# Two-layer transformer with windowed and full attention, gated mixer, feed-forward networks

A Trainium2 kernel in Tile, and a series of changes to it. Each change is traced through the code, then its result is given.

`run` drives two layers over 1024 tokens in eight 128-row tiles: `mixer1` and `ffn1`, then `mixer2` and `ffn2`. Most matrix products on the tensor engine use operands split into a rounded high part and a remainder, and `mm3` sums three products in PSUM; the scalar and vector engines evacuate PSUM, and together with GpSimd they normalise and split. SBUF tiles come from tags with fixed slot counts: 17 of `U`, 11 of `W` for split weights, 3 of `R` for raw weights and 4 of `H` for transposed activations, with PSUM tiles under the tags D, M, F and S. Tile inserts the semaphores and hands a slot on once every access to its former tile is done, so each phase must find its slots in the order of first writes. Intermediate residuals pass through DRAM tiles such as `x2d` and `x3d`.

## The inputs

The reference program's inputs, by name, type and shape:

~~~text
x: float32 [1, 1024, 1024]
c: float32 [1, 1024]
w_ada: float32 [1, 1024, 6144]
b_ada: float32 [1, 6144]
pre_mix_g: float32 [1, 1024]
w_in: float32 [1, 1024, 2824]
ml_conv_w: float32 [1, 4, 1024]
ml_conv_b: float32 [1, 1024]
ml_i_b: float32 [1, 4]
ml_f_b: float32 [1, 4]
ml_norm_g: float32 [1, 4, 128]
attn_sinks: float32 [1, 8]
attn_norm_g: float32 [1, 512]
w_out: float32 [1, 1024, 1024]
post_mix_g: float32 [1, 1024]
pre_ffn_g: float32 [1, 1024]
w_up: float32 [1, 1024, 5632]
ffn_conv_w: float32 [1, 3, 5632]
ffn_conv_b: float32 [1, 5632]
w_down: float32 [1, 2816, 1024]
post_ffn_g: float32 [1, 1024]
norm1_g_2: float32 [1, 1024]
w_in_2: float32 [1, 1024, 1280]
q_norm_g_2: float32 [1, 64]
k_norm_g_2: float32 [1, 64]
pool_w_2: float32 [1, 4, 128, 128]
pool_b_2: float32 [1, 4, 128]
pool_scale_2: float32 [1, 512]
w_out_2: float32 [1, 1024, 1024]
norm2_g_2: float32 [1, 1024]
w_gate_2: float32 [1, 1024, 2816]
w_up_2: float32 [1, 1024, 2816]
w_down_2: float32 [1, 2816, 1024]
~~~

## The kernel

This version passes the check below. Parts that the changes do not touch are left out, as marked.

~~~python
import math
from contextlib import ExitStack
import numpy as np
import concourse.bass as bass
import concourse.tile as tile
from concourse import mybir
F32 = mybir.dt.float32
F32R = mybir.dt.float32r
AF = mybir.ActivationFunctionType
ALU = mybir.AluOpType
AX = mybir.AxisListType
P = 128
D = 1024
S = 1024
NT = S // P
KD = D // P
FF = 2816
NP = FF // P
SLOT = 1056
NU, NW, NR = 17, 11, 3
EPS = 1e-6
NEG = -1e30
PRM = {"mlw": (0, 32), "mlb": (32, 8), "ffw": (40, 132), "ffb": (172, 44), "ang": (216, 4), "plb": (220, 4), "pls": (224, 4), "c": (228, 8), "gb": (236, 2)}
NPRM = 238
CST = {}
# ... lines 26 to 29 left out
NCST = _o
WINDOWS = (2, 4, 8, 16)
class Net:
    def __init__(self, tc, io):
        self.tc, self.nc, self.io = tc, tc.nc, io
        self.ctx = ExitStack()
        e = self.ctx.enter_context
        self.cp = e(tc.tile_pool(name="cp", bufs=1))
        self.hp = e(tc.tile_pool(name="hp", bufs=4))
        self.up = e(tc.tile_pool(name="up", bufs=NU))
        self.sp = e(tc.tile_pool(name="sp", bufs=4))
        self.ps = None
        self.dp = e(tc.tile_pool(name="dp", bufs=1, space=bass.MemoryType.DRAM))
        self.n_hi = 0
        self.uid = 0
    def nm(self, s):
        self.uid += 1
        return f"{s}_{self.uid}"
    def U(self, dt=F32, name="u"):
        return self.up.tile([P, SLOT], dt, tag="U", name=self.nm(name))
    def W(self, dt=F32, name="w"):
        return self.up.tile([P, SLOT], dt, tag="W", name=self.nm(name), bufs=NW)
    def R(self, name="r"):
        return self.up.tile([P, SLOT], F32, tag="R", name=self.nm(name), bufs=NR)
    def H(self, dt=F32R):
        return self.hp.tile([P, KD, 512], dt, tag="H", name=self.nm("h"))
    def Dps(self):
        return self.ps.tile([P, 1024], F32, tag="D", name=self.nm("d"), bufs=self.banks[0])
    def Mps(self):
        return self.ps.tile([P, 512], F32, tag="M", name=self.nm("m"), bufs=self.banks[1])
    def Fps(self):
        return self.ps.tile([P, 512], F32, tag="F", name=self.nm("f"), bufs=self.banks[2])
    def Sps(self):
        return self.ps.tile([P, 512], F32, tag="S", name=self.nm("s"), bufs=self.banks[3])
    def psum(self, d, m, f, s=0):
        if self.ps is not None:
            self.ps_ctx.close()
        self.ps_ctx = ExitStack()
        self.banks = (d, m, f, s)
        self.ps = self.ps_ctx.enter_context(self.tc.tile_pool(name=self.nm("ps"), bufs=1, space=bass.MemoryType.PSUM, reuse_waits="tile"))
    def small(self, n, name="s"):
        return self.sp.tile([P, n], F32, tag=f"s{n}", name=self.nm(name), bufs=12 if n <= 4 else 4)
    def split(self, hi, lo, src, eng=None):
        nc = self.nc
        if eng is None:
            eng = "act" if self.n_hi % 2 else "pool"
            self.n_hi += 1
        if eng == "act":
            nc.scalar.activation(hi, src, AF.Copy)
        elif eng == "dve":
            nc.vector.tensor_copy(hi, src)
        else:
            nc.gpsimd.tensor_scalar(hi, src, 1.0, 0.0, op0=ALU.mult, op1=ALU.add)
        nc.vector.tensor_tensor(lo, src, hi.bitcast(F32), op=ALU.subtract)
    def mm3(self, out, a, b, start, stop):
        nc = self.nc
        nc.tensor.matmul(out, a[0], b[0], start=start, stop=False)
        nc.tensor.matmul(out, a[0], b[1], start=False, stop=False)
        nc.tensor.matmul(out, a[1], b[0], start=False, stop=stop)
    def weights(self, items):
        self.w_items, self.w_raw, self.w_split, self.w_at = items, [], [], 0
    def w_load(self, upto):
        while len(self.w_raw) < min(upto, len(self.w_items)):
            ap = self.w_items[len(self.w_raw)]
            t = self.R("raw")
            self.nc.sync.dma_start(out=t[:, 0:ap.shape[1]], in_=ap)
            self.w_raw.append(t[:, 0:ap.shape[1]])
    def w_prep(self, upto):
        self.w_load(upto)
        while len(self.w_split) < min(upto, len(self.w_items)) and len(self.w_split) not in self.w_H:
            raw = self.w_raw[len(self.w_split)]
            n = raw.shape[1]
            hi, lo = self.W(F32R, "hi"), self.W(F32R, "lo")
            self.split(hi[:, 0:n], lo[:, 0:n], raw)
            self.w_split.append((hi[:, 0:n], lo[:, 0:n]))
    def w_next(self, ahead, raw_ahead=2):
        i = self.w_at
        self.w_at += 1
        self.w_prep(i + 1 + ahead)
        self.w_load(i + 1 + ahead + raw_ahead)
        return self.w_split[i]
    def rstd(self, ss, n, scale=1.0 / D, eps=EPS):
        r = self.small(n, "rstd")
        self.nc.gpsimd.tensor_scalar(r, ss, scale, eps, op0=ALU.mult, op1=ALU.add)
        self.nc.gpsimd.tensor_tensor(r, r, self.neghalf[:, 0:n], op=ALU.pow)
        return r
    def sumsq(self, src):
        ss = self.small(1, "ss")
        self.nc.scalar.activation(self.junk, src, AF.Square, accum_out=ss)
        return ss
    def to_hT(self, h, hT, n):
        nc = self.nc
        half, o = n // 4, (n % 4) * P
        hi, lo = hT[0][half], hT[1][half]
        for b in range(2):
            pt = self.Mps()
            for k in range(4):
                nc.tensor.transpose(pt[:, k * P:(k + 1) * P], h[:, (4 * b + k) * P:(4 * b + k + 1) * P], self.ident)
            ptv = pt.rearrange("p (k t) -> p k t", k=4)
            a, c = hi[:, 4 * b:4 * b + 4, o:o + P], lo[:, 4 * b:4 * b + 4, o:o + P]
            nc.scalar.activation(a, ptv, AF.Copy)
            nc.vector.tensor_tensor(c, ptv, a.bitcast(F32), op=ALU.subtract)
    def new_hT(self):
        hT = ([None, None], [None, None])
        return hT
    def hT_alloc(self, hT, half):
        hT[0][half] = self.H()
        hT[1][half] = self.H()
    def st(self, hT, n, k):
        o = (n % 4) * P
        return hT[0][n // 4][:, k, o:o + P], hT[1][n // 4][:, k, o:o + P]
    def mv(self, hT, half, k):
        return hT[0][half][:, k, :], hT[1][half][:, k, :]
    def form_a(self, hT, w):
        d = self.Dps()
        for half in range(2):
            for k in range(KD):
                ws = tuple(x[:, k * P:(k + 1) * P] for x in w)
                self.mm3(d[:, half * 512:(half + 1) * 512], ws, self.mv(hT, half, k), k == 0, k == KD - 1)
        return d
    def form_b(self, out, hT, n, w, per):
        N = out.shape[1]
        for k in range(KD):
            t, j = w[k // per], k % per
            self.mm3(out, self.st(hT, n, k), tuple(x[:, j * N:(j + 1) * N] for x in t), k == 0, k == KD - 1)
    def bvec(self, ap, n=1024, slot=None):
        t = (slot or self.U)(name="bv")
        self.nc.sync.dma_start(out=t[:, 0:n], in_=ap.partition_broadcast(P))
        return t[:, 0:n]
    def mod_acc(self, j):
        nc = self.nc
        acc = self.U(name="acc")[:, 0:1024]
        nc.gpsimd.memset(acc, 0.0)
        nc.sync.dma_start(out=acc[0:1], in_=self.io["b_ada"][j * D:(j + 1) * D].unsqueeze(0))
        return acc
    def mod_k(self, acc, j, k, slot):
        w = slot(name="ada")[:, 0:1024]
        self.nc.sync.dma_start(out=w, in_=self.io["w_ada"][k * P:(k + 1) * P, j * D:(j + 1) * D])
        self.nc.vector.scalar_tensor_tensor(acc, w, self.cact[:, k:k + 1], acc, op0=ALU.mult, op1=ALU.add)
# ... lines 169 to 208 left out
    def step(self, gen, n=1):
        for _ in range(n):
            next(gen, None)
    def mod_row(self, j, slot=None):
        return self.bvec(self.modr[j, :], slot=slot)
    def weights_in_H(self):
        hi, lo = self.H(), self.H()
        out = []
        for i in range(4):
            self.w_load(self.w_at + 3)
            raw = self.w_raw[self.w_at]
            self.w_split.append(None)
            self.w_at += 1
            a, b = (x[:, 2 * i:2 * i + 2, :].rearrange("p a b -> p (a b)") for x in (hi, lo))
            self.split(a, b, raw)
            out.append((a, b))
        return out
    def run(self):
        nc, tc, io = self.nc, self.tc, self.io
        cst = self.cp.tile([P, NCST], F32, name="cst")
        prm = self.cp.tile([P, NPRM], F32, name="prm")
# ... lines 230 to 232 left out
        C = lambda n: cst[:, CST[n][0]:CST[n][0] + CST[n][1]]
        R = lambda n: prm[:, PRM[n][0]:PRM[n][0] + PRM[n][1]]
        self.C, self.prm_of = C, R
        self.ident, self.ones = C("ident"), C("ones")
        self.neghalf = self.cp.tile([P, 16], F32, name="neghalf")
        nc.gpsimd.memset(self.neghalf, -0.5)
        self.junk = self.cp.tile([P, 1024], mybir.dt.bfloat16, name="junk")
        self.modr = self.dp.tile([6, D], F32, name="modr")
        self.vmd = self.dp.tile([NT, P, 512], F32, name="vmd")
        self.ogd = self.dp.tile([NT, P, 512], F32, name="ogd")
        self.oad = self.dp.tile([NT, P, 512], F32, name="oad")
        self.x1d = self.dp.tile([S, D], F32, name="x1d")
        self.x2d = self.dp.tile([S, D], F32, name="x2d")
        self.x3d = self.dp.tile([S, D], F32, name="x3d")
# ... lines 247 to 272 left out
    def start(self):
        nc, io = self.nc, self.io
        c = self.prm_of("c")
        self.cact = self.cp.tile([P, 8], F32, name="cact")
# ... lines 277 to 280 left out
        def load_x(n):
            x = self.U(name="x")
            nc.sync.dma_start(out=x[:, 0:1024], in_=io["x"][n * P:(n + 1) * P, :])
            xs.append(x[:, 0:1024])
            rs.append(self.rstd(self.sumsq(xs[n]), 1))
# ... lines 286 to 295 left out
        def norm(n):
            if n % 4 == 0:
                self.hT_alloc(hT, n // 4)
            nc.vector.scalar_tensor_tensor(xs[n], xs[n], rs[n], Gs, op0=ALU.mult, op1=ALU.mult)
            if n:
                nc.gpsimd.tensor_tensor(xs[n], xs[n], sh, op=ALU.add)
            else:
                nc.vector.tensor_tensor(xs[n], xs[n], shp, op=ALU.add)
                nc.scalar.activation(sh, shp, AF.Copy)
            self.to_hT(xs[n], hT, n)
        self.mods = self.mod_steps()
        norm(0)
        norm(1)
        wv = [self.w_next(0) for _ in range(4)]
        for n in range(NT):
            vp = self.Fps()
            self.form_b(vp, hT, n, wv, 2)
            v = self.U(name="v")[:, 0:512]
            nc.scalar.activation(v, vp, AF.Copy)
            nc.sync.dma_start(out=self.vmd[n], in_=v)
            if n + 2 < NT:
# ... lines 317 to 320 left out
    def mixer1(self, hT):
# ... lines 322 to 326 left out
        sinkb = self.cp.tile([P, 8], F32, name="sinkb")
        nc.sync.dma_start(out=sinkb, in_=io["attn_sinks"].partition_broadcast(P))
        nsink = self.cp.tile([P, 8], F32, name="nsink")
        nc.vector.tensor_scalar(nsink, sinkb, -1.0, None, op0=ALU.mult)
        mkr = self.cp.tile([P, 640], F32R, name="mkr")
        nc.vector.tensor_copy(mkr[:, 0:128], self.ident)
# ... lines 333 to 336 left out
        def rope1(a, b, src, n):
            G = src.shape[1]
            s4 = src.rearrange("p g (e d) -> p g e d", e=2)
            a4 = a.rearrange("p g (e d) -> p g e d", e=2)
            b4 = b.rearrange("p g (e d) -> p g e d", e=2)
            nc.vector.tensor_tensor(a4, s4, cos1[:, n, :].unsqueeze(1).unsqueeze(1).broadcast_to([P, G, 2, 32]), op=ALU.mult)
            nc.vector.tensor_tensor(b4[:, :, 0, :], s4[:, :, 1, :], nsin1[:, n, :].unsqueeze(1).broadcast_to([P, G, 32]), op=ALU.mult)
            nc.vector.tensor_tensor(b4[:, :, 1, :], s4[:, :, 0, :], sin1[:, n, :].unsqueeze(1).broadcast_to([P, G, 32]), op=ALU.mult)
            nc.gpsimd.tensor_tensor(a, a, b, op=ALU.add)
        wkv = [self.w_next(1) for _ in range(2)]
        kT = [self.U(F32R, "kT")[:, 0:1024] for _ in range(4)]
        vs = [self.U(F32R, "vs")[:, 0:1024].rearrange("p (n g e d) -> p n g e d", n=4, g=2, e=2) for _ in range(2)]
        for n in range(NT):
            kp = self.Fps()[:, 0:264]
            self.form_b(kp, hT, n, wkv, 4)
            t = self.U(name="kr")
            a, b = (t[:, i * 128:i * 128 + 128].rearrange("p (g d) -> p g d", g=2) for i in range(2))
            rope1(a, b, kp[:, 0:128].rearrange("p (g d) -> p g d", g=2), n)
            v = vs[n // 4][:, n % 4]
            kv = kp[:, 128:256].rearrange("p (g d) -> p g d", g=2)
            nc.scalar.activation(v[:, :, 0, :], kv, AF.Copy)
            nc.vector.tensor_tensor(v[:, :, 1, :], kv, v[:, :, 0, :].bitcast(F32), op=ALU.subtract)
            nc.scalar.copy(gt[:, :, 4 * n:4 * n + 4], kp[:, 256:264].rearrange("p (e h) -> p e h", e=2))
            self.k_stack(a, kT, n)
            self.step(self.mods, 2 if n < 2 else 1)
        self.psum(0, 3, 2, 3)
        wq = [self.w_next(0) for _ in range(4)]
        rat = self.cp.tile([P, 8], F32, name="rat")
        oT = {}
        def q_proj(n):
            qp = self.Fps()
            self.form_b(qp, hT, n, wq, 2)
            t = self.U(name="qr")
            a, b = (t[:, i * 512:i * 512 + 512].rearrange("p (g d) -> p g d", g=8) for i in range(2))
            rope1(a, b, qp.rearrange("p (g d) -> p g d", g=8), n)
            return self.q_stack(a)
        def scores(n, g, qT):
            lo = max(n - 1, 0)
            mk = maskr[1 if n else 0]
            p4 = self.U(name="p4")[:, 0:1024].rearrange("p (h k) -> p h k", h=4)
            mx, den, es = self.small(4, "mx"), self.small(4, "den"), self.small(4, "es")
            hs = slice(4 * g, 4 * g + 4)
            for pr in range(2):
                sp = self.Sps().rearrange("p (i k) -> p i k", i=2)
                for j in range(2):
                    i = 2 * pr + j
                    nc.tensor.matmul(sp[:, j], identr, mk, start=True, stop=False)
                    for e in range(2):
                        nc.tensor.matmul(sp[:, j], qT[:, 4 * g + i, :], kT[2 * g + e][:, lo * P:lo * P + 256], start=False, stop=(e == 1))
                mp = mx[:, 2 * pr:2 * pr + 2]
                nc.vector.reduce_max(mp, sp, axis=AX.X)
                nc.vector.scalar_tensor_tensor(mp, mp, -0.125, nsink[:, 4 * g + 2 * pr:4 * g + 2 * pr + 2], op0=ALU.mult, op1=ALU.min)
                for j in range(2):
                    i = 2 * pr + j
                    nc.scalar.activation(p4[:, i], sp[:, j], AF.Exp, bias=mx[:, i:i + 1], scale=0.125, accum_out=den[:, i:i + 1])
            nc.vector.tensor_tensor(es, sinkb[:, hs], mx, op=ALU.add)
            nc.scalar.activation(es, es, AF.Exp)
            nc.vector.tensor_tensor(den, den, es, op=ALU.add)
            nc.vector.reciprocal(den, den)
            nc.gpsimd.tensor_tensor(p4, p4, den.unsqueeze(2).broadcast_to([P, 4, 256]), op=ALU.mult)
            return p4
        def values(n, g, p4):
            lo = max(n - 1, 0)
            ov = self.Mps()
            for pr in range(2):
# ... lines 402 to 405 left out
                pt = self.U(F32R, "pt")[:, 0:1024].rearrange("p (e kb i q) -> p e kb i q", e=2, kb=2, i=2)
                nc.scalar.activation(pt[:, 0], tp, AF.Copy)
                nc.vector.tensor_tensor(pt[:, 1], tp, pt[:, 0].bitcast(F32), op=ALU.subtract)
                for kb in range(2):
                    for e in range(2):
                        vk = vs[(lo + kb) // 4][:, (lo + kb) % 4, g].rearrange("p e d -> p (e d)")
                        nc.tensor.matmul(ov[:, pr * 256:pr * 256 + 256], vk, pt[:, e, kb].rearrange("p i q -> p (i q)"),
                                         start=(kb == 0 and e == 0), stop=(kb == 1 and e == 1))
            if g == 0:
                oT[n] = self.U(name="oT")
            o = oT[n][:, 0:512].rearrange("p (j t) -> p j t", j=4)
            self.o_sum(o[:, 2 * g:2 * g + 2], ov)
            if g == 1:
                sq = oT[n][:, 512:1024].rearrange("p (j t) -> p j t", j=4)
                nc.scalar.activation(sq, o, AF.Square)
                mp = self.Mps()
                for j in range(4):
                    nc.tensor.matmul(mp[:, 0:1], sq[:, j], self.ones[:, 0:1], start=(j == 0), stop=(j == 3))
                nc.scalar.copy(rat[:, n:n + 1], mp[:, 0:1])
                nc.gpsimd.tensor_tensor(o, o, R("ang").unsqueeze(2).broadcast_to([P, 4, P]), op=ALU.mult)
                nc.sync.dma_start(out=self.oad[n], in_=oT.pop(n)[:, 0:512])
        jobs = [(n, g) for n in range(NT) for g in range(2)]
        qT, p4s = {}, {}
        done = [0, 0]
        def tick():
            if done[0] < len(jobs):
                n, g = jobs[done[0]]
                p4s[n, g] = scores(n, g, qT[n])
                done[0] += 1
            if done[1] + 2 < done[0] or (done[0] == len(jobs) and done[1] < len(jobs)):
                values(*jobs[done[1]], p4s.pop(jobs[done[1]]))
                done[1] += 1
# ... lines 438 to 446 left out
        def o_proj(n, w):
            op = self.Fps()
            self.form_b(op, hT, n, w, 2)
            og = self.U(name="og")[:, 0:512]
            nc.scalar.activation(og, op, AF.Tanh, scale=0.5)
            nc.vector.scalar_tensor_tensor(og, og, 1.0, hg, op0=ALU.add, op1=ALU.mult)
            nc.sync.dma_start(out=self.ogd[n], in_=og)
# ... lines 454 to 461 left out
        wh = self.cp.tile([P, 40], F32, name="wh")
        nc.vector.tensor_scalar(wh, self.prm[:, 0:40], 0.5, None, op0=ALU.mult)
        taps = wh[:, 0:32].rearrange("p (m j) -> p m j", j=4)
        QK = {}
# ... lines 466 to 489 left out
        def at_part(n):
# ... lines 491 to 493 left out
            ao = self.W(F32R, "ao")[:, 0:1024].rearrange("p (e j t) -> p e j t", e=2, j=4)
            self.split(ao[:, 0], ao[:, 1], oa, "act")
            y = ys[n] = self.U(name="y")[:, 0:1024]
            for half in range(2):
                hs = slice(half * 512, half * 512 + 512)
                ps = self.Fps()
                for j in range(4):
                    self.mm3(ps, (ao[:, 0, j], ao[:, 1, j]), tuple(x[:, hs] for x in wat[j]), j == 0, j == 3)
                nc.scalar.activation(y[:, hs], ps, AF.Copy, scale=rat[:, n:n + 1])
        def ml_prep(n):
            hn = ml.pop(n)
            m = self.Mps()
            for h in range(4):
                nc.tensor.transpose(m[:, h * P:(h + 1) * P], hn[:, h * P:(h + 1) * P], self.ident)
            ho = hos[n] = self.U(F32R, "ho")[:, 0:1024].rearrange("p (e j t) -> p e j t", e=2, j=4)
            mv = m.rearrange("p (j t) -> p j t", j=4)
            nc.scalar.activation(ho[:, 0], mv, AF.Copy)
            nc.vector.tensor_tensor(ho[:, 1], mv, ho[:, 0].bitcast(F32), op=ALU.subtract)
        def ml_part(n):
            ho, y = hos.pop(n), ys[n]
            xr = self.W(name="xr")[:, 0:1024]
            nc.sync.dma_start(out=xr, in_=io["x"][n * P:(n + 1) * P, :])
            for half in range(2):
# ... lines 517 to 520 left out
                nc.vector.tensor_tensor(y[:, hs], y[:, hs], ps, op=ALU.add)
            r = self.rstd(self.sumsq(y), 1)
            nc.vector.scalar_tensor_tensor(y, y, r, G1, op0=ALU.mult, op1=ALU.mult)
            nc.vector.tensor_tensor(xr, xr, y, op=ALU.add)
            nc.sync.dma_start(out=self.x1d[n * P:(n + 1) * P, :], in_=xr)
            r = self.rstd(self.sumsq(xr), 1)
            nc.vector.scalar_tensor_tensor(y, xr, r, Gs2, op0=ALU.mult, op1=ALU.mult)
            nc.gpsimd.tensor_tensor(y, y, sh2, op=ALU.add)
        def tr(n):
            if n % 4 == 0:
                self.hT_alloc(h2T, n // 4)
            self.to_hT(ys.pop(n), h2T, n)
        for t in range(NT + 3):
            if t >= 3:
# ... lines 535 to 539 left out
            if 1 <= t <= NT:
                ml[t - 1] = self.ml_mid(t - 1, gates, q_of, state.pop(t - 1), st)
            if t == 2:
                o_proj(6, wo)
                o_proj(7, wo)
                wat, wml = self.weights_in_H(), self.weights_in_H()
                G1, Gs2, sh2 = (self.mod_row(j, self.W) for j in (2, 4, 3))
                at_part(0)
            if t >= 3:
                if t - 2 < NT:
                    at_part(t - 2)
                ml_part(t - 3)
            if t == NT + 2:
                for n in range(4):
                    tr(n)
        for n in range(4, NT):
            tr(n)
        return h2T
    def k_stack(self, a, kT, n):
        nc = self.nc
        ks = self.U(F32R, "ks")[:, 0:512].rearrange("p (g e r d) -> p g e r d", g=2, e=2, r=2)
        ab = a.unsqueeze(2).broadcast_to([P, 2, 2, 64])
        nc.scalar.activation(ks[:, :, 0], ab, AF.Copy)
        nc.vector.tensor_tensor(ks[:, :, 1], ab, ks[:, :, 0].bitcast(F32), op=ALU.subtract)
        m = self.Mps()
        for i in range(4):
            nc.tensor.transpose(m[:, i * P:(i + 1) * P], ks[:, i // 2, i % 2].rearrange("p r d -> p (r d)").bitcast(F32), self.ident)
        for i in range(4):
            nc.scalar.activation(kT[i][:, n * P:(n + 1) * P], m[:, i * P:(i + 1) * P], AF.Copy)
    def q_stack(self, a, slot=None):
        nc = self.nc
        qs = self.U(F32R, "qs")[:, 0:1024].rearrange("p (g e d) -> p g e d", g=8, e=2)
        nc.scalar.activation(qs[:, :, 0], a, AF.Copy)
        nc.vector.tensor_tensor(qs[:, :, 1], a, qs[:, :, 0].bitcast(F32), op=ALU.subtract)
        qT = (slot or self.U)(F32R, "qT")[:, 0:1024]
        for b in range(2):
            m = self.Mps()
            for i in range(4):
                nc.tensor.transpose(m[:, i * P:(i + 1) * P], qs[:, 4 * b + i].rearrange("p e d -> p (e d)").bitcast(F32), self.ident)
            nc.scalar.activation(qT[:, b * 512:b * 512 + 512], m, AF.Copy)
        return qT.rearrange("p (h t) -> p h t", h=8)
    def o_sum(self, out, ov):
        nc = self.nc
        o4 = ov.rearrange("p (j e t) -> p j e t", j=2, e=2)
        tmp = self.sp.tile([P, 256], F32, tag="C", name=self.nm("otmp"), bufs=2).rearrange("p (j t) -> p j t", j=2)
        nc.scalar.copy(tmp[0:64], o4[64:128, :, 0])
        nc.scalar.copy(tmp[64:128], o4[0:64, :, 1])
        nc.vector.tensor_tensor(out[0:64], o4[0:64, :, 0], tmp[0:64], op=ALU.add)
        nc.vector.tensor_tensor(out[64:128], o4[64:128, :, 1], tmp[64:128], op=ALU.add)
    def gates(self, gt):
        nc, ident = self.nc, self.ident
        K = 32
# ... lines 592 to 594 left out
        A = self.cp.tile([K, P], F32, name="gateA")
        gb = self.prm_of("gb")[0:K]
        m = self.Mps()
        for i in range(2):
            nc.tensor.transpose(m[0:K, i * P:(i + 1) * P], gt[:, i], ident)
        nc.vector.tensor_scalar(B, m[0:K, 0:P], gb[:, 0:1], None, op0=ALU.add)
        nc.vector.tensor_scalar(f, m[0:K, P:2 * P], gb[:, 1:2], None, op0=ALU.add)
        nc.vector.scalar_tensor_tensor(t, f, -1.0, f, op0=ALU.mult, op1=ALU.min)
        nc.scalar.activation(t, t, AF.Exp)
# ... lines 604 to 620 left out
        nc.vector.tensor_scalar(A, M, p, -1.0, op0=ALU.max, op1=ALU.mult)
        nc.vector.tensor_scalar(W1, A, p, None, op0=ALU.add)
        nc.vector.tensor_scalar(M, B, A[:, P - 1:P], None, op0=ALU.add)
        nc.vector.tensor_tensor(t, A, b, op=ALU.subtract)
        nc.scalar.activation(m2, W1[:, P - 1:P], AF.Exp)
        nc.vector.tensor_scalar(dd, ident[0:K, 0:K], m2, None, op0=ALU.mult)
        d = self.Mps()
        nc.tensor.matmul(d[:, 4 * K:5 * K], self.ones[0:K], dd, start=True, stop=True)
        for i, x in enumerate((B, W1, M, t)):
            nc.tensor.transpose(d[:, i * K:(i + 1) * K], x, ident[0:K, 0:K])
        col = self.cp.tile([P, 5 * K], F32, name="col")
# ... lines 632 to 635 left out
    def ml_front(self, c, gates, q_of, k_of):
# ... lines 637 to 639 left out
        W = w1[:, 0:512].rearrange("p (h t) -> p h t", h=4)
# ... lines 641 to 664 left out
    def ml_mid(self, c, gates, q_of, tiles, st):
# ... lines 666 to 668 left out
        W = w1[:, 0:512].rearrange("p (h t) -> p h t", h=4)
        num = w1[:, 512:1028].rearrange("p (h c) -> p h c", h=4)
        v = vo[:, 0:516].rearrange("p (h c) -> p h c", h=4)
        if c < NT - 1:
# ... lines 673 to 677 left out
            new = self.sp.tile([P, 516], F32, tag="C", name=self.nm("C"), bufs=2).rearrange("p (h c) -> p h c", h=4)
# ... lines 679 to 710 left out
    def ffn1(self, h2T):
# ... lines 712 to 715 left out
        def up(m):
            d = self.form_a(h2T, self.w_next(2))
            z = self.U(name="z")[:, 0:1024]
            nc.scalar.activation(z, d, AF.Identity, bias=ffb[:, m:m + 1], scale=ffw[:, m, 2:3])
            for j in (1, 2):
                nc.vector.scalar_tensor_tensor(z[:, j:1024], d[:, 0:1024 - j], ffw[:, m, 2 - j:3 - j], z[:, j:1024], op0=ALU.mult, op1=ALU.add)
            return z
        def pair(p):
            g = up(p)
            nc.scalar.activation(g, g, AF.Gelu_apprx_tanh)
            v = up(NP + p)
            nc.vector.tensor_tensor(g, g, v, op=ALU.mult)
            return self.hidden(g)
        def down(hid, first, last):
            w = [self.w_next(1) for _ in hid]
            for n in range(NT):
                if first:
                    y[n] = self.U(name="y")[:, 0:1024]
                self.down_tile(y[n], hid, w, n, first)
                if last:
                    last(n)
        hids = []
        for p in range(NP):
            hids.append(pair(p))
            if p >= 2 and p % 2 == 0:
                down(hids[:2], p == 2, None)
                hids = hids[2:]
        G2 = self.mod_row(5, self.W)
        n1 = self.bvec(io["norm1_g_2"], slot=self.W)
        h3T = self.new_hT()
        def chain(n):
            r = self.rstd(self.sumsq(y[n]), 1)
            xr = self.U(name="xr")[:, 0:1024]
            nc.sync.dma_start(out=xr, in_=self.x1d[n * P:(n + 1) * P, :])
            nc.vector.scalar_tensor_tensor(y[n], y[n], r, G2, op0=ALU.mult, op1=ALU.mult)
            nc.gpsimd.tensor_tensor(xr, xr, y[n], op=ALU.add)
            nc.sync.dma_start(out=self.x2d[n * P:(n + 1) * P, :], in_=xr)
            r = self.rstd(self.sumsq(xr), 1)
            nc.vector.scalar_tensor_tensor(y[n], xr, r, n1, op0=ALU.mult, op1=ALU.mult)
            if n >= 1:
                tr(n - 1)
            if n == NT - 1:
                tr(n)
        def tr(n):
            if n % 4 == 0:
                self.hT_alloc(h3T, n // 4)
            self.to_hT(y[n], h3T, n)
        down(hids, False, chain)
        return h3T
    def hidden(self, g):
        hi, lo = self.U(F32R, "hh")[:, 0:1024], self.U(F32R, "hl")[:, 0:1024]
        self.split(hi, lo, g)
        return hi, lo
    def down_tile(self, y, hid, w, n, first):
        nc = self.nc
        ts = slice(n * P, n * P + P)
        for half in range(2):
            hs = slice(half * 512, half * 512 + 512)
            ps = self.Fps()
            for j in range(len(hid)):
                self.mm3(ps, tuple(x[:, ts] for x in hid[j]), tuple(x[:, hs] for x in w[j]), j == 0, j == len(hid) - 1)
            if first:
                nc.scalar.activation(y[:, hs], ps, AF.Copy)
            else:
                nc.vector.tensor_tensor(y[:, hs], y[:, hs], ps, op=ALU.add)
    def mixer2(self, h3T):
        nc, io, C, R = self.nc, self.io, self.C, self.prm_of
        tab = self.U(name="rope2")[:, 0:1024]
        nc.sync.dma_start(out=tab, in_=io["rope2"])
        cos2 = tab[:, 0:512].rearrange("p (n d) -> p n d", n=NT)
        sin2, nsin2 = (tab[:, i:i + 256].rearrange("p (n a d) -> p n a d", n=NT, a=2) for i in (512, 768))
        gq, gk = (self.cp.tile([P, 64], F32, name=f"g{i}") for i in "qk")
        nc.sync.dma_start(out=gq, in_=io["q_norm_g_2"].partition_broadcast(P))
        nc.sync.dma_start(out=gk, in_=io["k_norm_g_2"].partition_broadcast(P))
        def normed(src, G, g, n, scale, eps):
            t = self.U(name="qn")
            a, b = (t[:, i * 512:i * 512 + G * 64] for i in range(2))
            a3, b3 = (x.rearrange("p (g d) -> p g d", g=G) for x in (a, b))
            nc.scalar.activation(a, src, AF.Copy)
            nc.scalar.activation(b, a, AF.Square)
            ss = self.small(G, "ssq")
            nc.vector.reduce_sum(ss, b3, axis=AX.X)
            r = self.rstd(ss, G, scale, eps)
            nc.vector.tensor_tensor(a3, a3, r.unsqueeze(2).broadcast_to([P, G, 64]), op=ALU.mult)
            nc.gpsimd.tensor_tensor(a3, a3, g.unsqueeze(1).broadcast_to([P, G, 64]), op=ALU.mult)
            a5 = a.rearrange("p (g a e d) -> p g a e d", g=G, a=2, e=2)
            b5 = b.rearrange("p (g a e d) -> p g a e d", g=G, a=2, e=2)
            bc = lambda x: x[:, n].unsqueeze(1).broadcast_to([P, G, 2, 16])
            nc.vector.tensor_tensor(b5[:, :, :, 0], a5[:, :, :, 1], bc(nsin2), op=ALU.mult)
            nc.vector.tensor_tensor(b5[:, :, :, 1], a5[:, :, :, 0], bc(sin2), op=ALU.mult)
            nc.vector.tensor_tensor(a3, a3, cos2[:, n].unsqueeze(1).broadcast_to([P, G, 64]), op=ALU.mult)
            nc.vector.tensor_tensor(a, a, b, op=ALU.add)
            return a3
        edge = C("edge")
        groups = (3, 2, 1, 0)
        us = {g: self.U(name="u")[:, 0:1040] for g in groups}
        wu = [self.w_next(0) for _ in groups]
        for g in groups:
            nc.gpsimd.memset(us[g][:, 0:8], 0.0)
            nc.gpsimd.memset(us[g][:, 1032:1040], 0.0)
        pT = [None] * 4
        def u_half(i, half):
            m = self.Fps()
            for k in range(KD):
                self.mm3(m, tuple(x[:, k * P:(k + 1) * P] for x in wu[i]), self.mv(h3T, half, k), k == 0, k == KD - 1)
            nc.scalar.activation(us[groups[i]][:, 8 + half * 512:520 + half * 512], m, AF.Copy)
        def window(g):
            w, u = WINDOWS[g], us[g]
            eng = nc.gpsimd if g >= 2 else nc.vector
            s, step = u, 1
            f = self.U(name="f")[:, 0:1040]
            while step < w:
                L = 1040 - 2 * step + 1
# ... lines 829 to 839 left out
        def pooled(g, pl):
            pw = self.sp.tile([P, 128], F32, tag="C", name=self.nm("pw"), bufs=2)
            nc.sync.dma_start(out=pw, in_=io["pool_w_2"][g])
            d = self.Dps()
            for half in range(2):
                hs = slice(half * 512, half * 512 + 512)
                nc.tensor.matmul(d[:, hs], pw, pl[:, hs], start=True, stop=True)
            nc.vector.tensor_scalar(pl, d, R("plb")[:, g:g + 1], R("pls")[:, g:g + 1], op0=ALU.add, op1=ALU.mult)
            pT[g] = self.hidden(pl)
        for i in range(4):
            u_half(i, 0)
        wkv = None
        pls = {}
        for i in range(4):
            u_half(i, 1)
            pls[groups[i]] = window(groups[i])
            if i:
                pooled(groups[i - 1], pls.pop(groups[i - 1]))
        wkv = [self.w_next(1) for _ in range(2)]
        kT = [self.U(F32R, "kT")[:, 0:1024] for _ in range(4)]
        vs = [self.U(F32R, "vs")[:, 0:1024].rearrange("p (n g e d) -> p n g e d", n=4, g=2, e=2) for _ in range(2)]
        for n in range(NT):
            kp = self.Fps()[:, 0:256]
            self.form_b(kp, h3T, n, wkv, 4)
            v = vs[n // 4][:, n % 4]
            kv = kp[:, 128:256].rearrange("p (g d) -> p g d", g=2)
            nc.scalar.activation(v[:, :, 0, :], kv, AF.Copy)
            nc.vector.tensor_tensor(v[:, :, 1, :], kv, v[:, :, 0, :].bitcast(F32), op=ALU.subtract)
            a = normed(kp[:, 0:128], 2, gk, n, 1.0 / 64, EPS)
            self.k_stack(a, kT, n)
            if n == 0:
                pooled(0, pls.pop(0))
        wp = [self.w_next(0) for _ in range(4)]
        for n in range(NT):
            xr = self.U(name="x2")[:, 0:1024]
            nc.sync.dma_start(out=xr, in_=self.x2d[n * P:(n + 1) * P, :])
            self.down_tile(xr, pT, wp, n, False)
            nc.sync.dma_start(out=self.x3d[n * P:(n + 1) * P, :], in_=xr)
        wq = [self.w_next(0) for _ in range(4)]
        qT, prs, pts, aos = {}, {}, {}, []
        def q_proj(n):
            qp = self.Fps()
            self.form_b(qp, h3T, n, wq, 2)
            qT[n] = self.q_stack(normed(qp, 8, gq, n, 1.0, 64.0 * EPS), self.W if n < 3 else self.U)
        def scores(n, g, i):
            d = self.Dps()
            for half in range(2):
                for e in range(2):
                    nc.tensor.matmul(d[:, half * 512:half * 512 + 512], qT[n][:, 4 * g + i], kT[2 * g + e][:, half * 512:half * 512 + 512],
                                     start=(e == 0), stop=(e == 1))
            nmx, den = self.small(1, "nmx"), self.small(1, "den1")
            nc.vector.reduce_max(nmx, d, axis=AX.X, negate=True)
            pr = self.U(name="pr")[:, 0:1024]
            nc.scalar.activation(pr, d, AF.Exp, bias=nmx, accum_out=den)
            nc.vector.reciprocal(den, den)
            nc.gpsimd.tensor_scalar(pr, pr, den, 0.0, op0=ALU.mult, op1=ALU.add)
            return pr
        def turn(pr, pt, i):
            for b in range(2):
                m = self.Mps()
                for k in range(4):
                    nc.tensor.transpose(m[:, k * P:(k + 1) * P], pr[:, (4 * b + k) * P:(4 * b + k + 1) * P], self.ident)
                mv = m.rearrange("p (k t) -> p k t", k=4)
                a, c = (x[:, 4 * b:4 * b + 4, i * P:(i + 1) * P] for x in pt)
                nc.scalar.activation(a, mv, AF.Copy)
                nc.vector.tensor_tensor(c, mv, a.bitcast(F32), op=ALU.subtract)
        def pv(n, g, pt):
            if g == 0:
                aos.append(self.U(F32R, "ao")[:, 0:1024].rearrange("p (e j t) -> p e j t", e=2, j=4))
            ao = aos[n]
            ov = self.Fps()
            for kt in range(8):
                vk = vs[kt // 4][:, kt % 4, g].rearrange("p e d -> p (e d)")
                for e in range(2):
                    nc.tensor.matmul(ov, vk, pt[e][:, kt, :], start=(kt == 0 and e == 0), stop=(kt == 7 and e == 1))
            ot = self.sp.tile([P, 256], F32, tag="C", name=self.nm("ot"), bufs=2).rearrange("p (j t) -> p j t", j=2)
            self.o_sum(ot, ov)
            self.split(ao[:, 0, 2 * g:2 * g + 2], ao[:, 1, 2 * g:2 * g + 2], ot, "act")
        jobs = [(n, g, i) for n in range(NT) for g in range(2) for i in range(4)]
        LAG = 2
        for n in range(NT):
            q_proj(n)
        wa = [self.w_next(0) for _ in range(4)]
        for t in range(len(jobs) + LAG + 1):
            if t < len(jobs):
                prs[t] = scores(*jobs[t])
            if LAG <= t < len(jobs) + LAG:
                n, g, i = jobs[t - LAG]
                if i == 0:
                    pts[n, g] = (self.H(), self.H())
                turn(prs.pop(t - LAG), pts[n, g], i)
            if t > LAG and jobs[t - LAG - 1][2] == 3:
                n, g, _ = jobs[t - LAG - 1]
                pv(n, g, pts.pop((n, g)))
        n2 = self.bvec(io["norm2_g_2"], slot=self.R)
        h4T = self.new_hT()
        x3, h4 = [], {}
        def tr(n):
            if n % 4 == 0:
                self.hT_alloc(h4T, n // 4)
            self.to_hT(h4.pop(n), h4T, n)
        for n in range(NT):
            xr = self.U(name="x3")[:, 0:1024]
            x3.append(xr)
            nc.sync.dma_start(out=xr, in_=self.x3d[n * P:(n + 1) * P, :])
            ao = aos[n]
            for half in range(2):
                hs = slice(half * 512, half * 512 + 512)
                ps = self.Fps()
                for j in range(4):
                    self.mm3(ps, (ao[:, 0, j], ao[:, 1, j]), tuple(x[:, hs] for x in wa[j]), j == 0, j == 3)
                nc.vector.tensor_tensor(xr[:, hs], xr[:, hs], ps, op=ALU.add)
            r = self.rstd(self.sumsq(xr), 1)
            t = h4[n] = self.U(name="h4")[:, 0:1024]
            nc.vector.scalar_tensor_tensor(t, xr, r, n2, op0=ALU.mult, op1=ALU.mult)
            if n:
                tr(n - 1)
        tr(NT - 1)
        return h4T, x3
    def ffn2(self, h4T, x3):
        nc, io = self.nc, self.io
        def pair(p):
            d = self.form_a(h4T, self.w_next(2))
            z = self.U(name="z")[:, 0:1024]
            nc.scalar.activation(z, d, AF.Silu)
            d = self.form_a(h4T, self.w_next(2))
            nc.vector.tensor_tensor(z, z, d, op=ALU.mult)
            return self.hidden(z)
        def down(hid, last):
            w = [self.w_next(1) for _ in hid]
            for n in range(NT):
                self.down_tile(x3[n], hid, w, n, False)
                if last:
                    nc.sync.dma_start(out=io["out"][n * P:(n + 1) * P, :], in_=x3[n])
        hids = []
        for p in range(NP):
            hids.append(pair(p))
            if p >= 2 and p % 2 == 0:
                down(hids[:2], False)
                hids = hids[2:]
        down(hids, True)
def _cols(w, m):
    k = w.shape[0] // P
    return np.ascontiguousarray(w.reshape(k, P, m, P).transpose(2, 1, 0, 3).reshape(m, P, k * P))
def _ks(w, per):
    k, n = w.shape[0] // P, w.shape[1]
    return np.ascontiguousarray(w.reshape(k // per, per, P, n).transpose(0, 2, 1, 3).reshape(k // per, P, per * n))
def _feat(v):
    return v.reshape(-1, P).T
def _rope(pos, half):
    inv = np.float32(10000.0) ** (-np.arange(half, dtype=np.float32) / np.float32(half))
    ang = (pos.astype(np.float32)[:, None] * inv[None, :].astype(np.float32)).astype(np.float32)
    return np.cos(ang), np.sin(ang)
def _tok(t):
    return t.reshape(NT, P, -1).transpose(1, 0, 2).reshape(P, -1)
def _constants():
    i, j = np.arange(P)[:, None], np.arange(256)[None, :]
    c = {
        "ident": np.eye(P), "ones": np.ones((P, P)),
# ... lines 999 to 1017 left out
def _arrays(inputs):
# ... lines 1019 to 1025 left out
    prm = np.concatenate([
# ... lines 1027 to 1029 left out
        np.stack([np.tile(a[n], P // 4) for n in ("ml_i_b", "ml_f_b")], axis=1)], axis=1)
# ... lines 1031 to 1044 left out
def build(tc, io):
    Net(tc, io).run()
def kernel(**inputs):
    import concourse.bacc as bacc
    from concourse.bass_utils import run_bass_kernel_spmd
    nc = bacc.Bacc("TRN2", target_bir_lowering=False, num_devices=1)
    arrays = _arrays(inputs)
    io = {n: nc.dram_tensor(n, v.shape, mybir.dt.from_np(v.dtype), kind="ExternalInput").ap() for n, v in arrays.items()}
    io["out"] = nc.dram_tensor("out", (S, D), F32, kind="ExternalOutput").ap()
    with tile.TileContext(nc) as tc:
        build(tc, io)
    r = run_bass_kernel_spmd(nc, [arrays], core_ids=[0])
    return r.results[0]["out"].reshape(1, S, D)
~~~

## The check

Each version is built for the chip and then run in the instruction-level simulator with its race detector on. The run must end, and the outputs must be finite and agree with the reference within bounds. A version can fail by a data race (a PSUM bank conflict among them), a semaphore race, a deadlock, NaN or inf, wrong values, a read of memory that it has not written, or a refusal by the build. The simulator fills memory that was never written with NaN and refuses most reads of bytes that still belong to an earlier tile. Tile gives a tile its slot at its first write; tiles of one tag take their slots in the order in which the code first writes them, while other ready work may be reordered; a deadlock over slots is found when the kernel is built.

## Change 1, to the kernel above

~~~diff
--- before.py
+++ after.py
@@ -791,8 +791,7 @@
             t = self.U(name="qn")
             a, b = (t[:, i * 512:i * 512 + G * 64] for i in range(2))
             a3, b3 = (x.rearrange("p (g d) -> p g d", g=G) for x in (a, b))
-            nc.scalar.activation(a, src, AF.Copy)
-            nc.scalar.activation(b, a, AF.Square)
+            nc.scalar.activation(b, src, AF.Square)
             ss = self.small(G, "ssq")
             nc.vector.reduce_sum(ss, b3, axis=AX.X)
             r = self.rstd(ss, G, scale, eps)
~~~

In `normed`, the activation that copies `src` into `a` is removed, and the squares in `b` are computed from `src` directly. Two things are to be checked: whether `b` receives the same squares when `src` is read from its PSUM tile, and whether `a` holds the projected values when the multiply by `r` reads `a3`.

In the key loop `src` is `kp[:, 0:128]`, fp32 columns of an F tile that `self.form_b(kp, h3T, n, wkv, 4)` fills, and Tile orders the activation after the last matmul. The Trainium skill, "PSUM — Partial Sum Buffer", lets ScalarE read PSUM. `a` lay in an `F32` tile, so the removed copy rounded nothing, and `b` receives the same squares in columns 512 to 639. This place holds.

`t = self.U(name="qn")` takes its slot at that Square, which writes only `b`. The next lines write `ss` and `r`, which are other tiles. Then `nc.vector.tensor_tensor(a3, a3, ...)` works in place and reads columns 0 to 127 before anything has written them in this tile.

`U` slots are reused: all four `window` calls on the `us` tiles stand before the key loop, and a slot that a `u` tile has left still carries its bytes. At n = 0 the multiply reads such bytes in place of the projected keys. The simulator refuses the read, and a chip would compute keys from stale data.

Verdict: it reads memory that it has not written, or goes out of bounds.

Result: the version read memory that it had not written, or went out of bounds.

~~~text
RuntimeError: Attempt to read data for sbuf tensor qn_1460_9754 (id: 945) accessed memory that's potentially conflicting with
  - u_1396_9390 (line 49, 
~~~

## Change 2, to the kernel above

~~~diff
--- before.py
+++ after.py
@@ -566,12 +566,12 @@
             nc.tensor.transpose(m[:, i * P:(i + 1) * P], ks[:, i // 2, i % 2].rearrange("p r d -> p (r d)").bitcast(F32), self.ident)
         for i in range(4):
             nc.scalar.activation(kT[i][:, n * P:(n + 1) * P], m[:, i * P:(i + 1) * P], AF.Copy)
-    def q_stack(self, a, slot=None):
+    def q_stack(self, a):
         nc = self.nc
         qs = self.U(F32R, "qs")[:, 0:1024].rearrange("p (g e d) -> p g e d", g=8, e=2)
         nc.scalar.activation(qs[:, :, 0], a, AF.Copy)
         nc.vector.tensor_tensor(qs[:, :, 1], a, qs[:, :, 0].bitcast(F32), op=ALU.subtract)
-        qT = (slot or self.U)(F32R, "qT")[:, 0:1024]
+        qT = self.U(F32R, "qT")[:, 0:1024]
         for b in range(2):
             m = self.Mps()
             for i in range(4):
@@ -880,7 +880,7 @@
         def q_proj(n):
             qp = self.Fps()
             self.form_b(qp, h3T, n, wq, 2)
-            qT[n] = self.q_stack(normed(qp, 8, gq, n, 1.0, 64.0 * EPS), self.W if n < 3 else self.U)
+            qT[n] = self.q_stack(normed(qp, 8, gq, n, 1.0, 64.0 * EPS))
         def scores(n, g, i):
             d = self.Dps()
             for half in range(2):
@@ -905,7 +905,7 @@
                 nc.vector.tensor_tensor(c, mv, a.bitcast(F32), op=ALU.subtract)
         def pv(n, g, pt):
             if g == 0:
-                aos.append(self.U(F32R, "ao")[:, 0:1024].rearrange("p (e j t) -> p e j t", e=2, j=4))
+                aos.append((self.W if n < 3 else self.U)(F32R, "ao")[:, 0:1024].rearrange("p (e j t) -> p e j t", e=2, j=4))
             ao = aos[n]
             ov = self.Fps()
             for kt in range(8):
@@ -917,9 +917,7 @@
             self.split(ao[:, 0, 2 * g:2 * g + 2], ao[:, 1, 2 * g:2 * g + 2], ot, "act")
         jobs = [(n, g, i) for n in range(NT) for g in range(2) for i in range(4)]
         LAG = 2
-        for n in range(NT):
-            q_proj(n)
-        wa = [self.w_next(0) for _ in range(4)]
+        q_proj(0)
         for t in range(len(jobs) + LAG + 1):
             if t < len(jobs):
                 prs[t] = scores(*jobs[t])
@@ -931,6 +929,9 @@
             if t > LAG and jobs[t - LAG - 1][2] == 3:
                 n, g, _ = jobs[t - LAG - 1]
                 pv(n, g, pts.pop((n, g)))
+            if t % 8 == 3 and t // 8 + 1 < NT:
+                q_proj(t // 8 + 1)
+        wa = [self.w_next(0) for _ in range(4)]
         n2 = self.bvec(io["norm2_g_2"], slot=self.R)
         h4T = self.new_hT()
         x3, h4 = [], {}
~~~

The second mixer's `q_proj` calls are spread through the scores loop, every `qT` comes from `U`, the first three `ao` tiles come from `W`, and `wa` is prepared after the loop. Two things are to be checked: whether `pts` can get `H` slots while later `q_proj` calls still read `h3T`, and whether `wq`, `ao` and `wa` fit the `NW` slots in write order.

`hp` has `bufs=4`, and `h3T` fills all four with a high and a low tile per half. `form_b` reads half `n // 4`, so half 0 is last read by `q_proj(3)`, which `t % 8 == 3` places at t = 19, and half 1 by `q_proj(7)` at t = 51. `turn` first writes the two `H` tiles of `pts[0, 0]` at t = 2.

`q_proj(3)` cannot be moved ahead. It writes `qp = self.Fps()`, and F tiles are first written in code order. `pv(0, 0)` at t = 6 comes earlier with `ov = self.Fps()`, whose matmuls read `pts[0, 0]`. So `turn` waits for `H`, `H` for `q_proj(3)`, `q_proj(3)` for `ov`, and `ov` for `turn`. Meanwhile the M tiles of `turn` stay full, because their activation has no destination.

In `W`, `wq` has 8 tiles and `ao` 3, which is `NW` = 11; the 8 of `wa` would follow in the slots of `wq`. That count fits, but `wa` stands behind the first `ao` in write order, so its raw tiles wait too. The build stops on the `H` circle.

Verdict: it deadlocks.

Result: the version deadlocked.

~~~text
DeadlockException: Deadlock detected!
Tile raw_2097_13005 (needed by I-13006, InstDMACopy from kernel.py::95) is waiting for a slot of tag 'R' of pool 'up' (bufs=3); all of that tag's slots are held by raw_1552_10443, raw_1555_10449, raw_2094_12999.
Tile h_1576_10542 (needed by I-10549, InstActivation from kernel.py::904) is waiting for a slot of tag 'H' of pool 'hp' (bufs=4); all of that tag's slots are held by h_1332_9075, h_1333_9076, h_1370_9261, h_1371_9262.
Tile m_1584_10570 (needed by I-10571, InstMatmult from kernel.py::901) is waiting for a slot of tag 'M' of pool 'ps_478' (bufs=2); all of that tag's slots are held by m_1578_10544, m_1579_10551.
[cut]
~~~

## Change 3, to the kernel above

~~~diff
--- before.py
+++ after.py
@@ -357,7 +357,7 @@
             nc.scalar.activation(v[:, :, 0, :], kv, AF.Copy)
             nc.vector.tensor_tensor(v[:, :, 1, :], kv, v[:, :, 0, :].bitcast(F32), op=ALU.subtract)
             nc.scalar.copy(gt[:, :, 4 * n:4 * n + 4], kp[:, 256:264].rearrange("p (e h) -> p e h", e=2))
-            self.k_stack(a, kT, n)
+            self.k_stack(a, t, kT, n)
             self.step(self.mods, 2 if n < 2 else 1)
         self.psum(0, 3, 2, 3)
         wq = [self.w_next(0) for _ in range(4)]
@@ -369,7 +369,7 @@
             t = self.U(name="qr")
             a, b = (t[:, i * 512:i * 512 + 512].rearrange("p (g d) -> p g d", g=8) for i in range(2))
             rope1(a, b, qp.rearrange("p (g d) -> p g d", g=8), n)
-            return self.q_stack(a)
+            return self.q_turn(self.q_split(a))
         def scores(n, g, qT):
             lo = max(n - 1, 0)
             mk = maskr[1 if n else 0]
@@ -555,9 +555,9 @@
         for n in range(4, NT):
             tr(n)
         return h2T
-    def k_stack(self, a, kT, n):
-        nc = self.nc
-        ks = self.U(F32R, "ks")[:, 0:512].rearrange("p (g e r d) -> p g e r d", g=2, e=2, r=2)
+    def k_stack(self, a, t, kT, n):
+        nc = self.nc
+        ks = t[:, 512:1024].bitcast(F32R).rearrange("p (g e r d) -> p g e r d", g=2, e=2, r=2)
         ab = a.unsqueeze(2).broadcast_to([P, 2, 2, 64])
         nc.scalar.activation(ks[:, :, 0], ab, AF.Copy)
         nc.vector.tensor_tensor(ks[:, :, 1], ab, ks[:, :, 0].bitcast(F32), op=ALU.subtract)
@@ -566,11 +566,14 @@
             nc.tensor.transpose(m[:, i * P:(i + 1) * P], ks[:, i // 2, i % 2].rearrange("p r d -> p (r d)").bitcast(F32), self.ident)
         for i in range(4):
             nc.scalar.activation(kT[i][:, n * P:(n + 1) * P], m[:, i * P:(i + 1) * P], AF.Copy)
-    def q_stack(self, a, slot=None):
+    def q_split(self, a):
         nc = self.nc
         qs = self.U(F32R, "qs")[:, 0:1024].rearrange("p (g e d) -> p g e d", g=8, e=2)
         nc.scalar.activation(qs[:, :, 0], a, AF.Copy)
         nc.vector.tensor_tensor(qs[:, :, 1], a, qs[:, :, 0].bitcast(F32), op=ALU.subtract)
+        return qs
+    def q_turn(self, qs, slot=None):
+        nc = self.nc
         qT = (slot or self.U)(F32R, "qT")[:, 0:1024]
         for b in range(2):
             m = self.Mps()
@@ -787,15 +790,18 @@
         gq, gk = (self.cp.tile([P, 64], F32, name=f"g{i}") for i in "qk")
         nc.sync.dma_start(out=gq, in_=io["q_norm_g_2"].partition_broadcast(P))
         nc.sync.dma_start(out=gk, in_=io["k_norm_g_2"].partition_broadcast(P))
-        def normed(src, G, g, n, scale, eps):
+        def norm_a(src, G, scale, eps):
             t = self.U(name="qn")
-            a, b = (t[:, i * 512:i * 512 + G * 64] for i in range(2))
-            a3, b3 = (x.rearrange("p (g d) -> p g d", g=G) for x in (a, b))
+            a, b = (t[:, i * G * 64:(i + 1) * G * 64] for i in range(2))
             nc.scalar.activation(a, src, AF.Copy)
             nc.scalar.activation(b, a, AF.Square)
             ss = self.small(G, "ssq")
-            nc.vector.reduce_sum(ss, b3, axis=AX.X)
-            r = self.rstd(ss, G, scale, eps)
+            nc.vector.reduce_sum(ss, b.rearrange("p (g d) -> p g d", g=G), axis=AX.X)
+            return t, self.rstd(ss, G, scale, eps)
+        def norm_b(tr, G, g, n):
+            t, r = tr
+            a, b = (t[:, i * G * 64:(i + 1) * G * 64] for i in range(2))
+            a3 = a.rearrange("p (g d) -> p g d", g=G)
             nc.vector.tensor_tensor(a3, a3, r.unsqueeze(2).broadcast_to([P, G, 64]), op=ALU.mult)
             nc.gpsimd.tensor_tensor(a3, a3, g.unsqueeze(1).broadcast_to([P, G, 64]), op=ALU.mult)
             a5 = a.rearrange("p (g a e d) -> p g a e d", g=G, a=2, e=2)
@@ -858,17 +864,22 @@
         wkv = [self.w_next(1) for _ in range(2)]
         kT = [self.U(F32R, "kT")[:, 0:1024] for _ in range(4)]
         vs = [self.U(F32R, "vs")[:, 0:1024].rearrange("p (n g e d) -> p n g e d", n=4, g=2, e=2) for _ in range(2)]
-        for n in range(NT):
+        ka = {}
+        def k_proj(n):
             kp = self.Fps()[:, 0:256]
             self.form_b(kp, h3T, n, wkv, 4)
+            ka[n] = norm_a(kp[:, 0:128], 2, 1.0 / 64, EPS)
             v = vs[n // 4][:, n % 4]
             kv = kp[:, 128:256].rearrange("p (g d) -> p g d", g=2)
             nc.scalar.activation(v[:, :, 0, :], kv, AF.Copy)
             nc.vector.tensor_tensor(v[:, :, 1, :], kv, v[:, :, 0, :].bitcast(F32), op=ALU.subtract)
-            a = normed(kp[:, 0:128], 2, gk, n, 1.0 / 64, EPS)
-            self.k_stack(a, kT, n)
-            if n == 0:
-                pooled(0, pls.pop(0))
+        k_proj(0)
+        pooled(0, pls.pop(0))
+        for n in range(NT):
+            if n + 1 < NT:
+                k_proj(n + 1)
+            t = ka.pop(n)
+            self.k_stack(norm_b(t, 2, gk, n), t[0], kT, n)
         wp = [self.w_next(0) for _ in range(4)]
         for n in range(NT):
             xr = self.U(name="x2")[:, 0:1024]
@@ -876,11 +887,13 @@
             self.down_tile(xr, pT, wp, n, False)
             nc.sync.dma_start(out=self.x3d[n * P:(n + 1) * P, :], in_=xr)
         wq = [self.w_next(0) for _ in range(4)]
-        qT, prs, pts, aos = {}, {}, {}, []
+        qT, qa, prs, pts, aos = {}, {}, {}, {}, []
         def q_proj(n):
             qp = self.Fps()
             self.form_b(qp, h3T, n, wq, 2)
-            qT[n] = self.q_stack(normed(qp, 8, gq, n, 1.0, 64.0 * EPS), self.W if n < 3 else self.U)
+            qa[n] = norm_a(qp, 8, 1.0, 64.0 * EPS)
+        def q_turn(n):
+            qT[n] = self.q_turn(qa.pop(n), self.W if n < 3 else self.U)
         def scores(n, g, i):
             d = self.Dps()
             for half in range(2):
@@ -917,8 +930,13 @@
             self.split(ao[:, 0, 2 * g:2 * g + 2], ao[:, 1, 2 * g:2 * g + 2], ot, "act")
         jobs = [(n, g, i) for n in range(NT) for g in range(2) for i in range(4)]
         LAG = 2
-        for n in range(NT):
-            q_proj(n)
+        for n in range(NT + 2):
+            if n < NT:
+                q_proj(n)
+            if 1 <= n <= NT:
+                qa[n - 1] = self.q_split(norm_b(qa[n - 1], 8, gq, n - 1))
+            if n >= 2:
+                q_turn(n - 2)
         wa = [self.w_next(0) for _ in range(4)]
         for t in range(len(jobs) + LAG + 1):
             if t < len(jobs):
~~~

The second mixer's key and query preparation is split into stages that run a tile or two apart, and `k_stack` keeps `ks` in columns 512 to 1023 of the caller's tile. Two things are to be checked: whether those columns are disjoint from the `a` and `b` still in use, and whether the `U` tiles live in the staggered loops fit `NU` slots.

In the first mixer `a` and `b` are columns 0 to 127 and 128 to 255 of `t`. In the second, `norm_a` and `norm_b` with G = 2 both compute `i * G * 64`, again columns 0 to 255. `ks = t[:, 512:1024]` holds 2·2·2·64 = 512 columns above both, so writing it from `a` overlaps nothing. With G = 8, `a` and `b` fill the tile to column 1023, but that path calls `q_split`, which takes a `U` tile for `qs`.

In the key loop the lasting `U` tiles are `tab` 1, `pT` 8, `kT` 4 and `vs` 2, together 15. `k_proj(n + 1)` brings the second `qn`: 17, equal to `NU`. The next `qn` waits for the older one, whose last readers are the transposes in `k_stack`; these need an M tile and no further `U` slot.

In the query loop `pT` is done and 7 remain. Two `qn`, two `qs` and at most five `qT` in `U` reach 16. Of the four `s8` slots, one `ssq` and two `rstd` results are live. Every wait is on work issued earlier.

Verdict: it passes the check.

Result: the version passed the check.

## Change 4, on top of change 3

~~~diff
--- before.py
+++ after.py
@@ -357,7 +357,7 @@
             nc.scalar.activation(v[:, :, 0, :], kv, AF.Copy)
             nc.vector.tensor_tensor(v[:, :, 1, :], kv, v[:, :, 0, :].bitcast(F32), op=ALU.subtract)
             nc.scalar.copy(gt[:, :, 4 * n:4 * n + 4], kp[:, 256:264].rearrange("p (e h) -> p e h", e=2))
-            self.k_stack(a, t, kT, n)
+            self.k_stack(a, kT, n)
             self.step(self.mods, 2 if n < 2 else 1)
         self.psum(0, 3, 2, 3)
         wq = [self.w_next(0) for _ in range(4)]
@@ -555,9 +555,9 @@
         for n in range(4, NT):
             tr(n)
         return h2T
-    def k_stack(self, a, t, kT, n):
-        nc = self.nc
-        ks = t[:, 512:1024].bitcast(F32R).rearrange("p (g e r d) -> p g e r d", g=2, e=2, r=2)
+    def k_stack(self, a, kT, n):
+        nc = self.nc
+        ks = self.U(F32R, "ks")[:, 0:512].rearrange("p (g e r d) -> p g e r d", g=2, e=2, r=2)
         ab = a.unsqueeze(2).broadcast_to([P, 2, 2, 64])
         nc.scalar.activation(ks[:, :, 0], ab, AF.Copy)
         nc.vector.tensor_tensor(ks[:, :, 1], ab, ks[:, :, 0].bitcast(F32), op=ALU.subtract)
@@ -792,15 +792,14 @@
         nc.sync.dma_start(out=gk, in_=io["k_norm_g_2"].partition_broadcast(P))
         def norm_a(src, G, scale, eps):
             t = self.U(name="qn")
-            a, b = (t[:, i * G * 64:(i + 1) * G * 64] for i in range(2))
+            a, b = (t[:, i * 512:i * 512 + G * 64] for i in range(2))
             nc.scalar.activation(a, src, AF.Copy)
             nc.scalar.activation(b, a, AF.Square)
             ss = self.small(G, "ssq")
             nc.vector.reduce_sum(ss, b.rearrange("p (g d) -> p g d", g=G), axis=AX.X)
-            return t, self.rstd(ss, G, scale, eps)
-        def norm_b(tr, G, g, n):
-            t, r = tr
-            a, b = (t[:, i * G * 64:(i + 1) * G * 64] for i in range(2))
+            return a, b, self.rstd(ss, G, scale, eps)
+        def norm_b(abr, G, g, n):
+            a, b, r = abr
             a3 = a.rearrange("p (g d) -> p g d", g=G)
             nc.vector.tensor_tensor(a3, a3, r.unsqueeze(2).broadcast_to([P, G, 64]), op=ALU.mult)
             nc.gpsimd.tensor_tensor(a3, a3, g.unsqueeze(1).broadcast_to([P, G, 64]), op=ALU.mult)
@@ -878,8 +877,7 @@
         for n in range(NT):
             if n + 1 < NT:
                 k_proj(n + 1)
-            t = ka.pop(n)
-            self.k_stack(norm_b(t, 2, gk, n), t[0], kT, n)
+            self.k_stack(norm_b(ka.pop(n), 2, gk, n), kT, n)
         wp = [self.w_next(0) for _ in range(4)]
         for n in range(NT):
             xr = self.U(name="x2")[:, 0:1024]
~~~

`k_stack` again takes a `U` tile of its own for `ks`, and `norm_a` places `b` at column 512 and returns `a`, `b` and the `rstd` result. Two things are to be checked: whether `norm_b` addresses the same columns that `norm_a` wrote, and whether `ks` can get a `U` slot beside two `qn` tiles, `tab`, `pT`, `kT` and `vs`.

`norm_a` writes `a` from column 0 and `b` from column 512, each G * 64 wide, and returns those two views. `norm_b` unpacks them with `a, b, r = abr` and computes no columns of its own, so keys use 0 to 127 and 512 to 639, and queries 0 to 511 and 512 to 1023, as written. This place holds.

At n = 1 and 2 the live `U` tiles are `tab` 1, `pT` 8, `kT` 4, `vs[0]` 1 and two `qn`: 16, and `ks` is the seventeenth of `NU` = 17. At n = 3, `k_proj(4)` first writes `vs[1]`, because of `vs[n // 4]`. Now 17 are held before `k_stack` asks for `ks`, the eighteenth.

The older `qn` is read by the activation that writes this `ks`. The newer one waits for the next `k_stack`, whose `ks` is later in `U` order. `pT` is last read in the `wp` loop, where `down_tile` empties its F tiles into `xr`, a later `U` tile. `tab`, `kT` and `vs` wait for query and score work that also needs later `U` tiles. Every holder waits for `ks`.

Verdict: it deadlocks.

Result: the version deadlocked.

~~~text
DeadlockException: Deadlock detected!
Tile raw_1546_10431 (needed by I-10432, InstDMACopy from kernel.py::95) is waiting for a slot of tag 'R' of pool 'up' (bufs=3); all of that tag's slots are held by raw_1513_10165, raw_1516_10171, raw_1519_10177.
Tile lo_1518_10174 (needed by I-10176, InstTensorTensor from kernel.py::83) is waiting for a slot of tag 'W' of pool 'up' (bufs=11); all of that tag's slots are held by hi_1444_9703, hi_1446_9707, hi_1450_9715, hi_1511_10161, hi_1514_10167, hi_1517_10173, lo_1445_9704, lo_1447_9708, lo_1451_9716, lo_1512_10162, lo_1515_10168.
[cut]
~~~

## Change 5, to the kernel above

~~~diff
--- before.py
+++ after.py
@@ -566,12 +566,12 @@
             nc.tensor.transpose(m[:, i * P:(i + 1) * P], ks[:, i // 2, i % 2].rearrange("p r d -> p (r d)").bitcast(F32), self.ident)
         for i in range(4):
             nc.scalar.activation(kT[i][:, n * P:(n + 1) * P], m[:, i * P:(i + 1) * P], AF.Copy)
-    def q_stack(self, a, slot=None):
+    def q_stack(self, a):
         nc = self.nc
         qs = self.U(F32R, "qs")[:, 0:1024].rearrange("p (g e d) -> p g e d", g=8, e=2)
         nc.scalar.activation(qs[:, :, 0], a, AF.Copy)
         nc.vector.tensor_tensor(qs[:, :, 1], a, qs[:, :, 0].bitcast(F32), op=ALU.subtract)
-        qT = (slot or self.U)(F32R, "qT")[:, 0:1024]
+        qT = self.U(F32R, "qT")[:, 0:1024]
         for b in range(2):
             m = self.Mps()
             for i in range(4):
@@ -880,7 +880,7 @@
         def q_proj(n):
             qp = self.Fps()
             self.form_b(qp, h3T, n, wq, 2)
-            qT[n] = self.q_stack(normed(qp, 8, gq, n, 1.0, 64.0 * EPS), self.W if n < 3 else self.U)
+            qT[n] = self.q_stack(normed(qp, 8, gq, n, 1.0, 64.0 * EPS))
         def scores(n, g, i):
             d = self.Dps()
             for half in range(2):
@@ -917,9 +917,7 @@
             self.split(ao[:, 0, 2 * g:2 * g + 2], ao[:, 1, 2 * g:2 * g + 2], ot, "act")
         jobs = [(n, g, i) for n in range(NT) for g in range(2) for i in range(4)]
         LAG = 2
-        for n in range(NT):
-            q_proj(n)
-        wa = [self.w_next(0) for _ in range(4)]
+        q_proj(0)
         for t in range(len(jobs) + LAG + 1):
             if t < len(jobs):
                 prs[t] = scores(*jobs[t])
@@ -931,6 +929,9 @@
             if t > LAG and jobs[t - LAG - 1][2] == 3:
                 n, g, _ = jobs[t - LAG - 1]
                 pv(n, g, pts.pop((n, g)))
+            if t % 8 == 3 and t // 8 + 1 < NT:
+                q_proj(t // 8 + 1)
+        wa = [self.w_next(0) for _ in range(4)]
         n2 = self.bvec(io["norm2_g_2"], slot=self.R)
         h4T = self.new_hT()
         x3, h4 = [], {}
~~~

The second mixer's `q_proj` calls are spread through the scores loop, every `qT` comes from `U`, and `wa` is prepared after the loop. Two things are to be checked: whether the `qT`, `pr` and `ao` tiles live with `kT` and `vs` fit the `NU` slots in write order, and whether `pts` can get `H` slots while later `q_proj` calls still read `h3T`.

`tab`, four `kT` and two `vs` hold 7 `U` slots. `q_proj(7)` falls at t = 51, with six `ao`, `qT[6]` and the `pr` tiles of jobs 50 and 51 live: 16, and `qn` makes 17. The `cos2` multiply of that `normed` is the last reader of `tab`, so `qs` gets its slot, and `qT[7]` that of `qn`. At t = 62 there are 6 + 8 `ao` + 1 `qT` + 2 `pr` = 17, and a further `pr` waits for a `turn`, which needs no `U` slot. The count fits `NU`.

`hp` has `bufs=4`, all held by the two halves of `h3T`, high and low. Half 0 is last read by `q_proj(3)` at t = 19, half 1 by `q_proj(7)`. `turn` needs two `H` tiles for `pts[0, 0]` at t = 2.

F tiles are first written in code order. `pv(0, 0)` at t = 6 has `ov = self.Fps()`, ahead of the `qp` of `q_proj(3)`, and its matmuls read `pts[0, 0]`. `turn` waits for an `H` slot, the slot for `q_proj(3)`, `q_proj(3)` for `ov`, and `ov` for `turn`. The transposes of `turn` fill M tiles that cannot drain, and the build deadlocks.

Verdict: it deadlocks.

Result: the version deadlocked.

~~~text
DeadlockException: Deadlock detected!
Tile lo_2096_13002 (needed by I-13004, InstTensorTensor from kernel.py::83) is waiting for a slot of tag 'W' of pool 'up' (bufs=11); all of that tag's slots are held by hi_1544_10427, hi_1547_10433, hi_1550_10439, hi_1553_10445, hi_2092_12995, hi_2095_13001, lo_1545_10428, lo_1548_10434, lo_1551_10440, lo_1554_10446, lo_2093_12996.
Tile raw_2100_13011 (needed by I-13012, InstDMACopy from kernel.py::95) is waiting for a slot of tag 'R' of pool 'up' (bufs=3); all of that tag's slots are held by raw_1555_10449, raw_2094_12999, raw_2097_13005.
Tile h_1576_10542 (needed by I-10549, InstActivation from kernel.py::904) is waiting for a slot of tag 'H' of pool 'hp' (bufs=4); all of that tag's slots are held by h_1332_9075, h_1333_9076, h_1370_9261, h_1371_9262.
[cut]
~~~

## Change 6, to the kernel above

~~~diff
--- before.py
+++ after.py
@@ -905,7 +905,7 @@
                 nc.vector.tensor_tensor(c, mv, a.bitcast(F32), op=ALU.subtract)
         def pv(n, g, pt):
             if g == 0:
-                aos.append(self.U(F32R, "ao")[:, 0:1024].rearrange("p (e j t) -> p e j t", e=2, j=4))
+                aos.append((self.W if n < 3 else self.U)(F32R, "ao")[:, 0:1024].rearrange("p (e j t) -> p e j t", e=2, j=4))
             ao = aos[n]
             ov = self.Fps()
             for kt in range(8):
~~~

In `pv`, the first three `ao` tiles take slots of tag `W` in place of tag `U`. Two things are to be checked: whether each such `ao` can get a `W` slot beside `wa` and the `qT` tiles without a release that depends on `pv` itself, and whether those slots come free for the weight tiles of `ffn2`.

`wq` has 8 `W` tiles and `qT` 0 to 2 have 3, which is `NW` = 11. Every `q_proj` stands before the loop, so `wa` takes the 8 slots of `wq`. `ao` 0 is first written by the `split` in `pv(0, 0)` at t = 6 and needs the slot of `qT[0]`, last read by the scores of job 7 at t = 7. Those scores need a D tile and a `pr` in `U`, where `kT` 4, `vs` 2 and five `qT` leave 6 slots. `ov` drains into `ot`, and `pts[0, 1]` has the other two `H` slots, so nothing job 7 needs waits for `ao`. `ao` 1 and 2 follow `qT[1]` and `qT[2]` after jobs 15 and 23.

Then `wa` 8 and `ao` 3 fill `W`. The last loop reads them in `mm3` and otherwise needs F, M, `U`, `H` and `s1` tiles and `n2`. The two raw tiles loaded ahead leave `n2` the third `R` slot. None of this waits for a `W` tile of `ffn2`, whose weights come later in write order and take the slots as the loop releases them.

Verdict: it passes the check.

Result: the version passed the check.
